# A change to a kernel

A Trainium2 kernel in Tile. Each change is traced through the code before it is run; then its result is given, and at the end why.

## The inputs

From the reference program:

~~~python
D_MODEL = 1024
BATCH = 1
SEQ = 512
DEPTH = 2
CHUNK = 64
N_META = 16
Q_BLOCK = 128
EPS = 1e-6
N_BRANCH = 4
CONV_W = D_MODEL // 4
CONV_K = 3
MLSTM_HEADS = 4
MLSTM_HEAD_DIM = D_MODEL // 16
MLSTM_W = MLSTM_HEADS * MLSTM_HEAD_DIM
S5_GROUP_CH = 16
S5_W = D_MODEL // 4
S5_GROUPS = S5_W // S5_GROUP_CH
S5_STATE = 64
S5_DT_MIN = 1e-3
S5_DT_MAX = 1e-1
S5_C_SCALE = 0.5
MLA_HEADS = 8
MLA_NOPE = 64
MLA_ROPE = 32
MLA_V = 64
MLA_Q_LORA = 3 * D_MODEL // 8
MLA_KV_LORA = D_MODEL // 4
ROPE_THETA = 10000.0
MLA_W = MLA_HEADS * MLA_V
BRANCH_WIDTHS = (CONV_W, MLSTM_W, S5_W, MLA_W)
MIX_W = CONV_W + MLSTM_W + S5_W + MLA_W
D_FF = 4 * D_MODEL
IN_SPLITS = (
    N_BRANCH * D_MODEL,
    CONV_W, CONV_W, CONV_W,
    MLSTM_W, MLSTM_W, MLSTM_W, MLSTM_W,
    MLSTM_HEADS, MLSTM_HEADS,
    S5_W,
    MLA_Q_LORA, MLA_KV_LORA, MLA_ROPE,
)
IN_W = sum(IN_SPLITS)
kernel_name = "chunk_causal_gated_hybrid_encoder"
~~~

The reference program's inputs, by name, type and shape:

~~~text
x: float32 [1, 512, 1024]
meta: float32 [16, 1024]
norm_gains: float32 [2, 4, 1024]
w_in: float32 [2, 1024, 6824]
conv_w: float32 [2, 3, 256]
mlstm_gate_b: float32 [2, 8]
mlstm_norm: float32 [2, 256]
s5_a_re: float32 [2, 16, 64]
s5_a_im: float32 [2, 16, 64]
s5_log_step: float32 [2, 16]
s5_b_re: float32 [2, 16, 64, 16]
s5_b_im: float32 [2, 16, 64, 16]
s5_c_re: float32 [2, 16, 16, 64]
s5_c_im: float32 [2, 16, 16, 64]
s5_d: float32 [2, 256]
s5_glu: float32 [2, 256, 512]
mla_q_norm: float32 [2, 384]
mla_kv_norm: float32 [2, 256]
mla_w_uq: float32 [2, 384, 768]
mla_w_ukv: float32 [2, 256, 1024]
w_branch: float32 [2, 1280, 1024]
w_out: float32 [2, 1024, 1024]
mlp_w1: float32 [2, 1024, 4096]
mlp_w2: float32 [2, 4096, 1024]
~~~

## The kernel

This version passes the check below. Parts that the changes do not touch are left out, as marked.

~~~python
import math
from contextlib import ExitStack
import numpy as np
import concourse.bass as bass
import concourse.tile as tile
from concourse import mybir
from concourse._compat import with_exitstack
F32 = mybir.dt.float32
F32R = mybir.dt.float32r
I32 = mybir.dt.int32
AF = mybir.ActivationFunctionType
ALU = mybir.AluOpType
# ... lines 13 to 16 left out
T = 528
TS = (0, 16, 144, 272, 400, 528)
KS = (0, 128, 256, 384, 512, 528)
CUT = 272
HALF = ((0, CUT), (CUT, T))
LAST = ((META, CUT), (CUT, T))
# ... lines 23 to 59 left out
C_ID, C_TRI, C_MASK, C_BONE = 0, 128, 256, 260
NCST = 262
class Model:
# ... lines 63 to 67 left out
        at = 0.0
# ... lines 69 to 101 left out
    def dma(self, out, in_):
        o, i = self.cells(out), self.cells(in_)
        t = self.queue
        if i is not None:
            t = max(t, float(i[0].max()))
        if o is not None:
            t = max(t, float(o[1].max()))
        self.queue = t + max(0.46, math.prod(out.shape) * 4 / 360e3)
        if i is not None:
            np.maximum(i[1], self.queue + 2.0, out=i[1])
        if o is not None:
            o[:] = self.queue + 2.0
        self.last = max(self.last, self.queue + 2.0)
# ... lines 115 to 117 left out
        self.pool, self.bufs, self.model, self.far = pool, bufs, model, far
    def tile(self, shape, dtype, tag=None, name=None, bufs=None):
        bufs = bufs or self.bufs
        k = {} if tag is None else {"tag": tag, "bufs": bufs}
        t = self.pool.tile(shape, dtype, name=name, **k)
        self.model.opened(t, tag or name, bufs)
        if self.far:
            self.model.psum.add(t.name)
        return t
class Engine:
    def __init__(self, eng, model, cost, note):
        self.eng, self.model, self.cost, self.note, self.t = eng, model, cost, note, 0.0
    def __getattr__(self, name):
        f = getattr(self.eng, name)
        def call(*a, **k):
# ... lines 133 to 136 left out
            by = any(hasattr(k.get(x), "offset") for x in ("scalar", "scalar1", "scalar2", "scale", "bias"))
# ... lines 138 to 153 left out
        at = int(self.t / WINDOW)
# ... lines 155 to 167 left out
    def matmul(self, out, lhsT, rhs, start, stop):
        n, m, k = math.prod(rhs.shape[1:]), math.prod(lhsT.shape[1:]), lhsT.shape[0]
        if len(rhs.shape) == 3:
            out = out.rearrange("p (a n) -> p a n", a=rhs.shape[1])
        if rhs.dtype == F32:
            cost = self.switch(self.price(2 * max(2 * n + 6, 2 * m + 8), k), out, k, m)
        else:
            cost = self.switch(self.price(max(n + 32, 2 * m), k), out, 128, 128)
        parts = [rhs] if len(rhs.shape) < 3 else [rhs[:, j] for j in range(rhs.shape[1])]
        self.model.issue(self, cost, out, (lhsT, *parts), 0.21, start)
        i = self.eng.matmul(out, lhsT=lhsT, rhs=rhs, start=start, stop=stop)
        if self.note:
            self.note(i)
# ... lines 181 to 198 left out
def trunk(ctx, tc, xT, wall, wuq, par, s5bc, cst, rot, augq, augk, out, dbg=None):
# ... lines 200 to 202 left out
    PE = Tensor(nc.tensor, model, note)
# ... lines 204 to 210 left out
    wraw = pool(name="wraw", bufs=RAW)
# ... lines 212 to 217 left out
    mxp = pool(name="mxp", bufs=3, space=bass.MemoryType.PSUM)
    acp = pool(name="acp", bufs=2, space=bass.MemoryType.PSUM)
    dr = ctx.enter_context(tc.tile_pool(name="dr", bufs=1, space=bass.MemoryType.DRAM))
# ... lines 221 to 223 left out
    def mx_t():
        return mxp.tile([128, 512], F32, tag="mx", name="mx")
# ... lines 226 to 228 left out
    long, wanted = [0], [0]
# ... lines 230 to 237 left out
    def wk_t():
        return wk.tile([128, T], F32, tag="wk", name="wk")
# ... lines 240 to 245 left out
    def acc_t(n):
        return tp.tile([128, CUT], F32, tag="acc", name="acc", bufs=3)[:, :n]
    store, kinds = {}, {}
    free = list(range(NSLOT))
    def whole(n=1):
        ps = [i // 2 for i in free if i % 2 == 0 and i + 1 in free]
        ps.sort(key=lambda p: max(free.index(2 * p), free.index(2 * p + 1)))
        return ps[:n]
    def beside(kind):
        return [i for i in free if i ^ 1 not in free and kinds[i // 2] == kind]
    def avail(kind="f"):
        return 2 * len(whole(NSLOT)) + len(beside(kind))
    class Slot:
        def __init__(self, kind="f", id=None):
            if id is None:
                ids = beside(kind) or [2 * p for p in whole()]
                assert ids, "no slot is free"
                id = ids[0]
            p = id // 2
            if id ^ 1 in free:
                store[p] = big.tile([128, 2 * SLOT], F32, tag=f"H{p}", name=f"H{p}")
                kinds[p] = kind
            assert kinds[p] == kind
            free.remove(id)
            self.id, self.pair = id, store[p]
            self.t = self.pair[:, id % 2 * SLOT:id % 2 * SLOT + SLOT]
            self.hs = [self]
        def v(self, o, a, n):
            return self.t[:, o:o + a * n].rearrange("p (a n) -> p a n", n=n)
    def two(kind):
        p = whole()
        return [Slot(kind, 2 * p[0]), Slot(kind, 2 * p[0] + 1)] if p else [Slot(kind), Slot(kind)]
    def sides():
        p, q = whole(2)
        return [2 * p, 2 * q, 2 * p + 1, 2 * q + 1]
    def release(*xs):
        for x in xs:
            free.extend(s.id for s in x.hs)
    class Wide:
        def __init__(self, n=8, kind="f"):
            self.hs, self.t, self.kind = [], [], kind
            k = -(-n // 2)
            for _ in range(k // 2):
                for s in two(kind):
                    self.more(s)
            if k % 2:
                self.more()
        def more(self, slot=None):
            self.hs.append(slot or Slot(self.kind))
            self.t.append(self.hs[-1].v(0, 2, T))
        def at(self, m, c0, c1):
            return self.t[m // 2][:, m % 2, c0:c1]
    class Tok:
        def __init__(self, n=2, ids=None, kind="r"):
            self.hs, self.t, self.ids, self.kind = [], [], ids, kind
            for _ in range(n):
                self.more()
        def more(self):
            i = len(self.hs) // 2
            c0, c1 = HALF[0 if self.ids else i]
            for s in [Slot(self.kind, k) for k in self.ids[2 * i:2 * i + 2]] if self.ids else two(self.kind):
                self.hs.append(s)
                self.t.append(s.v(0, 4, c1 - c0))
        def at(self, m, c0, c1):
            if c0 < CUT < c1:
                o, p = m % 4 * CUT + c0, self.hs[m // 4].pair
                return p.rearrange("p (a n) -> p a n", n=SLOT)[:, :, o:o + CUT - c0]
            i = c0 // CUT
            o = 0 if i == 0 else META if self.ids else 0
            return self.t[2 * i + m // 4][:, m % 4, c0 - HALF[i][0] + o:c1 - HALF[i][0] + o]
        def drop(self, i):
            free.extend(s.id for s in self.hs[2 * i:2 * i + 2])
    def r(ap):
        return ap.bitcast(F32R)
    cs = cp.tile([128, NCST], F32, name="cs")
    pr = cp.tile([128, DEPTH, NPAR], F32, name="pr")
    ones = cp.tile([128, 128], F32, name="ones")
    zeros = cp.tile([4, 1], F32, name="zeros")
    ident = cs[:, C_ID:C_ID + 128]
    tri = cs[:, C_TRI:C_TRI + 128]
# ... lines 326 to 331 stand in the diff
    def ts(out, a, s1, op0, s2=None, op1=None):
        if op1 is None:
            V.tensor_scalar(out=out, in0=a, scalar1=s1, scalar2=None, op0=op0)
        else:
            V.tensor_scalar(out=out, in0=a, scalar1=s1, scalar2=s2, op0=op0, op1=op1)
    def stt(out, a, s, b, op0, op1):
        V.scalar_tensor_tensor(out=out, in0=a, scalar=s, in1=b, op0=op0, op1=op1)
    def dma(out, in_, by=None):
        model.dma(out, in_)
        (by or nc.sync).dma_start(out=out, in_=in_)
    def act(out, a, func, **k):
        S.activation(out=out, in_=a, func=func, **k)
    def copy(out, a, scale=1.0):
        act(out, a, AF.Copy, scale=scale)
    def vcopy(out, a):
        V.tensor_copy(out, a)
    def split(hi, lo, x):
        copy(r(hi), x)
        tt(r(lo), x, hi, ALU.subtract)
    def rsqrt(v, n, rows=128):
        y = sm.tile([128, 8], F32, tag="rs_y", name="rs_y", bufs=4)[:rows, :n]
        t = sm.tile([128, 8], F32, tag="rs_t", name="rs_t", bufs=4)[:rows, :n]
        ts(y.bitcast(I32), v.bitcast(I32), 1, ALU.logical_shift_right)
        ts(y.bitcast(I32), y.bitcast(I32), -1.0, ALU.mult, float(0x5F3759DF), ALU.add)
        yield 0
        tt(t, y, y, ALU.mult)
        yield 0
        stt(t, t, -0.5, v, ALU.mult, ALU.mult)
        yield 0
        stt(y, t, 1.5, y, ALU.add, ALU.mult)
        yield 0
        k = math.sqrt(0.375)
        tt(t, y, y, ALU.mult)
        yield 0
        stt(t, t, k, v, ALU.mult, ALU.mult)
        yield 0
        stt(t, t, -1.25 / k, t, ALU.add, ALU.mult)
        yield 0
        stt(y, t, 1.875, y, ALU.add, ALU.mult)
        yield 0
        return y
    exp_busy = []
    def exp_exact(out, x, shape):
        while exp_busy:
            yield "w"
        exp_busy.append(1)
        def w(tag):
            t = sm.tile([128, 20], F32, tag=tag, name=tag, bufs=1)
            return t[:, :math.prod(shape)].rearrange("p (a b) -> p a b", b=shape[1])
        xc, k, q, p2 = w("ex_x"), w("ex_k"), w("ex_q"), w("ex_p")
        ts(xc, x, -87.0, ALU.max, 88.0, ALU.min)
        yield 0
        ts(k, xc, 1.4426950408889634, ALU.mult, MAGIC, ALU.add)
        yield 0
        ts(k, k, MAGIC, ALU.subtract)
        yield 0
        stt(xc, k, -0.693145751953125, xc, ALU.mult, ALU.add)
        yield 0
        stt(xc, k, -1.42860677e-06, xc, ALU.mult, ALU.add)
        ts(p2.bitcast(I32), k, 127.0, ALU.add, 8388608.0, ALU.mult)
        yield 0
        ts(q, xc, 1.0 / 5040, ALU.mult)
        for f in (720.0, 120.0, 24.0, 6.0, 2.0, 1.0):
            yield 0
            stt(q, q, 1.0 / f, xc, ALU.add, ALU.mult)
        yield 0
        stt(out, q, 1.0, p2, ALU.add, ALU.mult)
        exp_busy.pop()
    def chunks_of(n):
        return [(0, 0), (128, 0)] + ([(n - 128, 384 - n)] if n > 256 else [])
    def col_sums(acc, n):
        ps = mx_t()
        ch = chunks_of(n)
        for i, (o, _) in enumerate(ch):
            PE.matmul(ps[:, i:i + 1], lhsT=acc[:, o:o + 128], rhs=ones[:, 0:1], start=True, stop=True)
        return ps[:, :len(ch)]
    def rows_of(y, n):
        yield "p"
        pb = mx_t()
        for i, (o, _) in enumerate(chunks_of(n)):
            PE.transpose(pb[:, o:o + 128], y[:, i:i + 1].to_broadcast([128, 128]), ident)
        return pb[:, :n]
    def sumsq(acc, src, first, scale=1.0):
        if first:
            act(acc, src, AF.Square, scale=scale)
        else:
            sq = tq()[:, :acc.shape[1]]
            act(sq, src, AF.Square, scale=scale)
            tt(acc, acc, sq, ALU.add)
    def rnorm(acc, n, inv):
# ... lines 422 to 424 left out
        ts(v, ps, inv, ALU.mult, EPS, ALU.add)
# ... lines 426 to 436 left out
        PE.matmul(ps, lhsT=wh, rhs=xh, start=first, stop=False)
        PE.matmul(ps, lhsT=wh, rhs=xl, start=False, stop=False)
        PE.matmul(ps, lhsT=wl, rhs=xh, start=False, stop=fin)
# ... lines 440 to 454 left out
    def spawn(g, at=None):
# ... lines 456 to 467 left out
    def tick():
        rest(False)
        while True:
# ... lines 471 to 477 left out
    def room(n, kind="f"):
        spins = 0
        while avail(kind) < n:
# ... lines 481 to 486 left out
    def until(done, *es):
        spins = 0
        while not done():
# ... lines 490 to 516 left out
    def load():
        if ptr[0] < len(order):
# ... lines 519 to 521 left out
            raw = slot.t if slot else wraw.tile([128, 1024], F32, tag="raw", name="raw")
            for a in (0, 512) if ptr[0] == 0 else (0,):
                b = a + 512 if ptr[0] == 0 else n
                dma(raw[:, a:b], ap[:, a:b])
                if a < b < n:
                    dma(h3.at(1, 0, CUT), xT[:, 1, 0:CUT])
            raws[ptr[0]] = (raw, n, slot)
            ptr[0] += 1
    def cut():
        while len(part) > 1 or part and ptr[1] not in raws:
            rest(True)
        raw, n, slot = raws.pop(ptr[1])
# ... lines 534 to 539 left out
        for a in (0, 512) if ptr[1] == 0 else (0,):
            b = a + 512 if ptr[1] == 0 else n
            copy(hi[:, a:b], raw[:, a:b])
            if b < n:
                scaled(0, 0, 1, h3, XH, XL, *HALF[0])
# ... lines 545 to 561 left out
    def W(l_, u):
        assert order[ptr[2]] == (l_, u), (order[ptr[2]], l_, u)
        while ptr[1] <= min(ptr[2] + look[0], len(order) - 1):
            cut()
        while part and part[0][0] <= ptr[2] + SOON:
# ... lines 567 to 580 left out
    def scaled(l, gi, m, h, XH, XL, c0, c1):
        a, hi = h.at(m, c0, c1), XH.at(m, c0, c1)
        copy(r(hi), a, scale=gain(l, gi, m))
# ... lines 584 to 591 left out
    def stat_rows(acc, c0, c1, R):
        y = yield from rnorm(acc, c1 - c0, 1.0 / D)
        copy(R[:, c0:c1], (yield from rows_of(y, c1 - c0)))
# ... lines 595 to 598 left out
    def rnorm2(ps, keep):
# ... lines 600 to 607 left out
        ts(v, v, EPS, ALU.add)
# ... lines 609 to 612 left out
    def run(g):
        while True:
# ... lines 615 to 618 left out
    def gains_of(l, gi, dg):
        for m in range(8):
            ts(dg.v(0, 8, 128)[:, m], ident, gain(l, gi, m), ALU.mult)
            yield 0
    def finish(h, y, acc, sq, c0, keep, dg, ht, o, other):
        fs = [[ac_t(), ac_t()], [mx_t(), mx_t()]]
        def residual(g):
            for i in range(2):
                ps = mm_t()
                for k in range(4):
                    t0 = c0 + 128 * i
                    PE.transpose(ps[:, 128 * k:128 * k + 128], h.at(4 * g + k, t0, t0 + 128), ident)
                copy(ht[i].t[:, 512 * g:512 * g + 512], ps)
# ... lines 632 to 638 left out
        ps = mx_t()
# ... lines 640 to 646 left out
        while other in gens and V.t < model.due(ps[:, 0:2]):
            step(other)
        rr = run(rnorm2(ps[:, 0:2], keep))
        for g in range(2):
            for i in range(2):
                w = slice(512 * g, 512 * g + 512)
                stt(o[i].t[:, w], fs[g][i], rr[:, i:i + 1], ht[i].t[:, w], ALU.mult, ALU.add)
                dma(out[:, 2048 + 1024 * i + 512 * g:2560 + 1024 * i + 512 * g], o[i].t[:, w])
    def chain(l, gi, h, y, acc, c0, c1, keep=None, nxt=None, stat=False, store=False, then=None, got=None):
# ... lines 656 to 660 left out
        held, sq = {}, []
        for m in range(10):
# ... lines 663 to 665 left out
            if 0 < m < 9:
                a = h.at(m - 1, c0, c1)
                tt(a, a, held.pop(m - 1), ALU.add)
                if nxt:
                    copy(r(nxt[2].at(m - 1, c0, c1)), a, scale=gain(nxt[0], nxt[1], m - 1))
                if stat:
                    sq.append(tq()[:, :n] if sq else new)
                    act(sq[-1], a, AF.Square)
                if store:
                    dma(out[:, (m - 1) * 256:m * 256], a)
            if m > 1 and nxt:
                stt(r(nxt[3].at(m - 2, c0, c1)), h.at(m - 2, c0, c1), gain(nxt[0], nxt[1], m - 2),
                    nxt[2].at(m - 2, c0, c1), ALU.mult, ALU.subtract)
                got[0] += 1
            if m > 2 and stat:
                tt(new, new, sq[m - 2], ALU.add)
            yield 0
        if then:
            then(new)
    def conv(l, c, u, y, cb, yh, yl):
        yield
        def cw(k):
            return pr[:, l, P_CW + c * 3 + k:P_CW + c * 3 + k + 1]
        ts(y, u[:, 0:T], cw(0), ALU.mult)
        stt(y, u[:, 1:T + 1], cw(1), y, ALU.mult, ALU.add)
        yield 0
        stt(y, u[:, 2:T + 2], cw(2), y, ALU.mult, ALU.add)
        tt(y, y, cb, ALU.mult)
        yield 0
        copy(r(yh.at(c, 0, T)), y)
        yield
        tt(r(yl.at(c, 0, T)), y, yh.at(c, 0, T), ALU.subtract)
    def s20(tag):
        return sm.tile([128, 5, 4], F32, tag=tag, name=tag, bufs=1)
    def spread(col, nq, nqt):
        rl = tq()[0:nq, :128 * nqt]
        vcopy(rl.rearrange("p (t d) -> p t d", d=64), col.unsqueeze(2).to_broadcast([nq, 2 * nqt, 64]))
        yield
        pb = mx_t()
        for t in range(nqt):
            PE.transpose(pb[:, t * 128:t * 128 + nq], rl[:, t * 128:t * 128 + 128], ident[0:nq, 0:nq])
        return pb
    def mlstm(l, last, qk, vx, ox, ym, ready):
        pT = mx_t()
        pT3 = pT[:, :5 * 64].rearrange("p (i c) -> p i c", c=64)
        for i in range(5):
            PE.transpose(pT3[:, i, :], pk[0:64, TS[i]:TS[i] + 128], ident[0:64, 0:64])
        x, na, e, q, z = s20("m_x"), s20("m_na"), s20("m_e"), s20("m_q"), s20("m_z")
        vcopy(x, pT3[:, :, 32:36])
        ts(q, x, 0.0, ALU.min)
        stt(na, q, 2.0, x, ALU.mult, ALU.subtract)
        yield from exp_exact(e, na, (5, 4))
        yield 0
        ts(z, e, 2.0, ALU.add)
        V.reciprocal(out=z, in_=z)
        tt(z, z, e, ALU.mult)
        tt(na, z, z, ALU.mult)
        ts(e, na, 2.0 / 17, ALU.mult)
        for d in (15, 13, 11, 9, 7, 5, 3):
            stt(e, e, 2.0 / d, na, ALU.add, ALU.mult)
        stt(e, e, 2.0, z, ALU.add, ALU.mult)
        lf = s20("m_lf")
        tt(lf, q, e, ALU.subtract)
        yield
        while not ready() or avail() < 5:
            yield "w"
        rows, mb, vs = Slot(), Wide(4), [Slot(), Slot()]
        Fr, Gr, Mr = rows.t[0:4, 0:T], rows.t[0:4, T:2 * T], pk[0:4, :]
        vt = [s.v(0, 5, 192) for s in vs]
        for hi_, (c0, c1) in enumerate(HALF):
            pr_ = mx_t()
            for i in ((0, 1, 2), (3, 4))[hi_]:
                n = TS[i + 1] - TS[i]
                PE.transpose(pr_[0:4, TS[i] - c0:TS[i + 1] - c0], lf[0:n, i, :], ident[0:n, 0:n])
            V.tensor_tensor_scan(out=Fr[:, c0:c1], data0=ones[0:4, 0:1].to_broadcast([4, c1 - c0]),
                                 data1=pr_[0:4, :c1 - c0],
                                 initial=0.0 if hi_ == 0 else Fr[:, c0 - 1:c0],
                                 op0=ALU.mult, op1=ALU.add)
        tt(Gr, pk[0:4, :], Fr, ALU.subtract)
        for c in range(2):
            G.memset(vt[c][:, 4], 0.0)
        yield 0
# ... lines 748 to 753 stand in the diff
            for c in range(2):
                PE.transpose(pv_[0:n, c * 128:c * 128 + 128], vx.at(c, KS[i], KS[i + 1]), ident)
            for c in range(2):
                copy(vt[c][0:n, i, :].rearrange("p (a d) -> p a d", d=64)[:, 0:3:2],
                     pv_[0:n, c * 128:c * 128 + 128].rearrange("p (a d) -> p a d", d=64))
            yield 0
        for c in range(2):
            G.memset(vt[c][:, :, 64:128], 1.0)
        release(vx)
        yield
        pg = mx_t()
        pg3 = pg[:, :40].rearrange("p (i c) -> p i c", c=8)
        for i in range(5):
            PE.transpose(pg3[0:KS[i + 1] - KS[i], i, 0:4], Gr[:, KS[i]:KS[i + 1]], ident[0:4, 0:4])
            PE.transpose(pg3[:, i, 4:8], Fr[:, TS[i]:TS[i] + 128], ident[0:4, 0:4])
        Gc, nm, E = s20("m_Gc"), s20("m_nm"), s20("m_E")
        vcopy(Gc[:, 0:4], pg3[:, 0:4, 0:4])
# ... lines 771 to 782 stand in the diff
        for q0, q1 in ([] if last else [(0, META)]) + [(META, T)]:
            for p in range(2):
                kgs = [(0,), (1,), (2, 3, 4)] if q0 else [(0,)]
                for kg in kgs:
                    steps.append((q0, q1, p, kg, kg == kgs[0], kg == kgs[-1]))
        tails, held, late = [], [], []
        def tail(num, q0, q1, p):
            n = q1 - q0
            nqt, nq, qi0 = max(1, n // 128), min(128, n), TS.index(q0)
            while avail() < 1:
                yield "w"
            zs = Slot()
            z, dd = zs.t[:, 0:n], zs.t[:, 512:512 + n]
            for i in range(2):
                a, b_ = slice(64 * i, 64 * i + 64), slice(64 - 64 * i, 128 - 64 * i)
                tt(z[a], num[i][a, :n], ox.at(p, q0, q1)[a], ALU.mult)
                copy(dd[a], num[i][b_, :n])
            held.pop()
            yield
            while len(late) == 2:
                yield "w"
            late.append(1)
            sqs = []
            for s0 in range(0, n, 256):
                sqs.append(tq()[:, :min(256, n)])
                act(sqs[-1], z[:, s0:min(n, s0 + 256)], AF.Square)
            yield
            pc = mx_t()
            for t in range(nqt):
                for o, x, sel in ((0, sqs[t // 2][:, t % 2 * 128:][:, :nq], cs[:, C_BONE:C_BONE + 2]),
                                  (8, dd[:, t * 128:t * 128 + nq], ident[:, 0:65:64])):
                    PE.matmul(pc[0:nq, o + t * 2:o + t * 2 + 2], lhsT=x, rhs=sel, start=True, stop=True)
            ab = sm.tile([128, 8], F32, tag="m_ab", name="m_ab")[0:nq, :2 * nqt]
            dc = sm.tile([128, 8], F32, tag="m_dc", name="m_dc")[0:nq, :2 * nqt]
            v = sm.tile([128, 8], F32, tag="m_v", name="m_v")[0:nq, :2 * nqt]
            vcopy(dc, pc[0:nq, 8:8 + 2 * nqt])
            ts(v, pc[0:nq, :2 * nqt], 1.0 / 64, ALU.mult)
            stt(ab, dc, -1.0, dc, ALU.mult, ALU.max)
            yield 0
            ab3 = ab.rearrange("p (t i) -> p t i", i=2)
            while e_E in gens:
                yield "w"
            tt(ab3, ab3, E[0:nq, qi0:qi0 + nqt, 2 * p:2 * p + 2], ALU.max)
            V.reciprocal(out=ab, in_=ab)
            yield 0
            tt(v, v, ab, ALU.mult)
            tt(v, v, ab, ALU.mult)
            ts(v, v, EPS, ALU.add)
            yield 0
            rr = yield from rsqrt(v, 2 * nqt, nq)
            tt(rr, rr, ab, ALU.mult)
            yield 0
            while not ym[0]:
                if avail("r") >= 2:
                    ym[0] = Wide(2, "r"), Wide(2, "r")
                else:
                    yield "w"
            for s0 in range(0, n, 256):
                w = min(256, n - s0)
                t0, nt = s0 // 128, max(1, w // 128)
                pb = yield from spread(rr[:, 2 * t0:2 * t0 + 2 * nt], nq, nt)
                y = tq()[:, :w]
                stt(y, z[:, s0:s0 + w], pr[:, l, P_MN + p:P_MN + p + 1], pb[:, :w], ALU.mult, ALU.mult)
                hi, lo = (x.at(p, q0 + s0, q0 + s0 + w) for x in ym[0])
                copy(r(hi), y)
                yield
                tt(r(lo), y, hi, ALU.subtract)
            late.pop()
            release(zs)
        def blocks(q0, q1, kg):
            c = 0
            for kt in kg:
                s0 = max(q0, KS[kt])
                yield kt, KS[kt + 1] - KS[kt], s0, c
                c += q1 - s0
        def pv(st, Ps, num):
            q0, q1, p, kg, first, fin = st
            for kt, nk, s0, c in blocks(q0, q1, kg):
                for i in range(2):
                    PE.matmul(num[i][:, s0 - q0:q1 - q0], lhsT=vt[p][:, kt, 64 * i:64 * i + 128],
# ... lines 863 to 869 left out
        while lent[0]:
            yield "w"
        for st in steps:
            q0, q1, p, kg, first, fin = st
            subs = list(blocks(q0, q1, kg))
            if first and prev is not None:
                pv(*prev)
                prev = None
                while held:
                    yield "w"
            while long[0] or wanted[0]:
                yield "w"
            long[0] = 1
            Sp = [mx_t() for _ in range(2)]
# ... lines 884 to 892 left out
            for kt, nk, s0, c in subs:
                n, off = q1 - s0, s0 - KS[kt]
                o = min(128 - off, n)
                for i in range(2):
# ... lines 897 to 901 left out
                    if o < n:
                        act(Dt[:, o:], mb.at(h, s0 + o, q1)[0:nk], AF.Exp, bias=b)
                    tt(Dt[:, :o], mb.at(h, s0, s0 + o)[0:nk], tri[0:nk, off:off + o], ALU.add)
# ... lines 905 to 913 left out
            long[0] = 0
# ... lines 915 to 917 left out
        while any(t in gens for t in tails):
            yield "w"
        ac_use[0] -= 1
        release(mb, *vs)
    sp = {}
    def s5_params():
# ... lines 924 to 927 left out
        are, aim = pr[:, :, P_ARE:P_ARE + 8], pr[:, :, P_AIM:P_AIM + 8]
# ... lines 929 to 933 left out
        ts(k, th, 1.0 / (2 * math.pi), ALU.mult, MAGIC, ALU.add)
        ts(k, k, MAGIC, ALU.subtract)
        stt(th, k, -TWO_PI_1, th, ALU.mult, ALU.add)
        stt(th, k, -TWO_PI_2, th, ALU.mult, ALU.add)
        ts(th, th, math.pi, ALU.min, -math.pi, ALU.max)
        act(si, th, AF.Sin)
        stt(k, th, -1.0, th, ALU.mult, ALU.max)
        ts(k, k, -1.0, ALU.mult, math.pi / 2, ALU.add)
# ... lines 942 to 967 left out
        ts(xr, lre[:, 0], -1.0, ALU.add)
# ... lines 969 to 989 left out
    def cmul(ore, oim, are, aim, lre, lim, t1, t2, conj=False):
# ... lines 991 to 1000 left out
    def s5_tables(l, rc, rs_, tmp):
# ... lines 1002 to 1006 left out
        while n < NC - 1:
            m = min(n, NC - 1 - n)
            yield 0
            yield from cmul(rc[:, :, n + 1:n + 1 + m], rs_[:, :, n + 1:n + 1 + m], rc[:, :, 1:1 + m], rs_[:, :, 1:1 + m],
                 rc[:, :, n:n + 1].to_broadcast([128, 8, m]), rs_[:, :, n:n + 1].to_broadcast([128, 8, m]),
                 a3(tmp, 0, 8, m), a3(tmp, 528, 8, m))
            n += m
    def s5_build(l, gp, IR, GR, IN, BX, bc):
# ... lines 1015 to 1022 left out
        def lam(t, k):
            return t[:, 0:k, l, p0:p0 + 4].unsqueeze(3).to_broadcast([128, k, 4, 32])
        def tmp(o, k):
            return IR[:, o:o + k * 128].rearrange("p (k a n) -> p k a n", a=4, n=32)
        zre = sp["zre"][:, l, p0:p0 + 4].unsqueeze(2).to_broadcast([128, 4, 32])
        zim = sp["zim"][:, l, p0:p0 + 4].unsqueeze(2).to_broadcast([128, 4, 32])
        ts(cmi, cmi, -1.0, ALU.mult)
        yield from cmul(bre[:, :, 96:128], bim[:, :, 96:128], bmr, bmi, zre, zim, a3(IR, 0, 4, 32), a3(IR, 512, 4, 32))
        yield 0
        yield from cmul(by(BX, 0, 0, 3), by(BX, 512, 0, 3), by(BX, 0, 3, 4).to_broadcast([128, 3, 4, 32]),
             by(BX, 512, 3, 4).to_broadcast([128, 3, 4, 32]), lam(sp["rre"], 3), lam(sp["rim"], 3),
             tmp(0, 3), tmp(512, 3))
        yield 0
        yield from cmul(by(GR, 0, 0, 4), by(GR, 512, 0, 4), cmr.unsqueeze(1).to_broadcast([128, 4, 4, 32]),
             cmi.unsqueeze(1).to_broadcast([128, 4, 4, 32]), lam(sp["lre"], 4), lam(sp["lim"], 4),
             tmp(0, 4), tmp(512, 4), conj=True)
        yield
        for src, dst in ((bre, ire), (bim, iim)):
            ps = mx_t()
            for a in range(4):
                PE.transpose(ps[:, a * 128:a * 128 + 128], src[:, a], ident)
            copy(dst, ps.rearrange("p (a n) -> p a n", n=128))
            yield 0
        kp = mx_t()
        k3 = kp[:, :128].rearrange("p (a n) -> p a n", n=32)
        for a in range(4):
            PE.matmul(k3[:, a], lhsT=bre[:, a], rhs=cmr[:, a], start=True, stop=False)
            PE.matmul(k3[:, a], lhsT=bim[:, a], rhs=cmi[:, a], start=False, stop=True)
        copy(kk, k3)
        dd = tq()[:, :128].rearrange("p (a n) -> p a n", n=32)
        tt(dd[96:128], ident[96:128, 96:128].unsqueeze(1).to_broadcast([32, 4, 32]),
           pr[96:128, l, P_DT + p0:P_DT + p0 + 4].unsqueeze(2).to_broadcast([32, 4, 32]), ALU.mult)
        tt(kk[96:128], kk[96:128], dd[96:128], ALU.add)
        yield
        for tin in range(4):
            for k in range(4 - tin):
                to = tin + k
                copy(intra[32 * tin:32 * tin + 32, :, 32 * to:32 * to + 32], kk[32 * (3 - k):32 * (3 - k) + 32])
            yield 0
    def s5_ahead(l):
        while avail() < 4:
            yield "w"
        hs = [Slot() for _ in range(4)]
        T0, T1, T2, T3 = (h.t for h in hs)
        bcs = [wk_t()[:, :512] for _ in range(2)]
        for gp in range(2):
            dma(bcs[gp], s5bc[l, gp])
        for gp in range(2):
            yield
            yield from s5_build(l, gp, T0, T1, T2, T3, bcs[gp])
            yield
            for i, (t, n) in enumerate(((T0, 1024), (T1, 1024), (T2, 512))):
                dma(mats[gp, i, :, 0:n], t[:, 0:n])
        release(hs.pop())
        yield from s5_tables(l, a3(T0, 0, 8, NC), a3(T1, 0, 8, NC), T2)
        yield
        for i, t in enumerate((T0, T1)):
            dma(tabs[i], t[:, :8 * NC])
        release(*hs)
    def s5_group(l, gp, u4, yt, ready, fill, on, rc, rs_):
        p0 = gp * 4
        while avail() < (5 if gp else 6):
            yield "w"
        hs = [Slot() for _ in range(5)]
        on.append(gp)
        IR, GR, IN, BB, BX = (h.t for h in hs)
        ire, iim = a3(IR, 0, 4, 128), a3(IR, 512, 4, 128)
        gre, gim, intra = a3(GR, 0, 4, 128), a3(GR, 512, 4, 128), a3(IN, 0, 4, 128)
        wre, wim = a3(BB, 0, 4, NC), a3(BB, 4 * NC, 4, NC)
        xre, xim = a3(BX, 0, 4, NC), a3(BX, 4 * NC, 4, NC)
        if l == 0:
            if gp == 0:
                yield from s5_tables(l, rc, rs_, BX)
            bc = IN[:, 512:1024]
            dma(bc, s5bc[l, gp])
            yield
            yield from s5_build(l, gp, IR, GR, IN, BX, bc)
        else:
            if gp == 0:
                for i, t in enumerate((rc, rs_)):
                    dma(t, tabs[i].rearrange("p (a n) -> p a n", n=NC))
            for i, (t, n) in enumerate(((IR, 1024), (GR, 1024), (IN, 512))):
                dma(t[:, 0:n], mats[gp, i, :, 0:n])
            yield
        rc, rs_ = rc[:, p0:p0 + 4], rs_[:, p0:p0 + 4]
        while not ready():
            yield "w"
        if gp == 0:
            yield from fill()
# ... lines 1112 to 1117 stand in the diff
                j = 2 * a2 + a
                PE.matmul(vr[:, a], lhsT=ire[:, j], rhs=u4[:, p0 + j], start=True, stop=True)
                PE.matmul(vi[:, a], lhsT=iim[:, j], rhs=u4[:, p0 + j], start=True, stop=True)
            ta_, tb_ = a3(BX, 0, 2, NC), a3(BX, 264, 2, NC)
            tt(ta_, vr, rc[:, sl], ALU.mult)
            tt(tb_, vi, rs_[:, sl], ALU.mult)
            tt(wre[:, sl], ta_, tb_, ALU.add)
            tt(ta_, vi, rc[:, sl], ALU.mult)
            tt(tb_, vr, rs_[:, sl], ALU.mult)
            tt(wim[:, sl], ta_, tb_, ALU.subtract)
            yield 0
        for j in range(4):
            rho = sp["rho"][:, l, p0 + j:p0 + j + 1].to_broadcast([128, NC])
            for w in (wre, wim):
                V.tensor_tensor_scan(out=w[:, j], data0=rho, data1=w[:, j], initial=0.0,
                                     op0=ALU.mult, op1=ALU.add)
        V.memset(xre[:, :, 0:1], 0.0)
        V.memset(xim[:, :, 0:1], 0.0)
        yield 0
        e = NC - 1
        ta_, tb_ = a3(IR, 0, 4, e), a3(IR, 4 * e, 4, e)
        tt(ta_, wre[:, :, :e], rc[:, :, :e], ALU.mult)
        tt(tb_, wim[:, :, :e], rs_[:, :, :e], ALU.mult)
        tt(xre[:, :, 1:], ta_, tb_, ALU.subtract)
        yield 0
        tt(ta_, wim[:, :, :e], rc[:, :, :e], ALU.mult)
        tt(tb_, wre[:, :, :e], rs_[:, :, :e], ALU.mult)
        tt(xim[:, :, 1:], ta_, tb_, ALU.add)
        yield
        for a2 in range(2):
            py = mx_t()
            y3 = a3(py, 0, 2, NC)
            for a in range(2):
                j = 2 * a2 + a
                PE.matmul(y3[:, a], lhsT=intra[:, j], rhs=u4[:, p0 + j], start=True, stop=False)
                PE.matmul(y3[:, a], lhsT=gre[:, j], rhs=xre[:, j], start=False, stop=False)
                PE.matmul(y3[:, a], lhsT=gim[:, j], rhs=xim[:, j], start=False, stop=True)
            for a in range(2):
                j = 2 * a2 + a
                for tau in range(4):
                    dst = yt.at(gp, 0, T)[32 * j:32 * j + 32].rearrange("p (c t) -> p c t", t=4)[:, :, tau]
                    copy(dst, y3[32 * tau:32 * tau + 32, a])
            yield 0
        release(*hs)
    def s5(l, su, yt, y5, ready, on):
        if l == 0:
            yield from s5_params()
        while avail() < 10:
            yield "w"
        hu, ht = Slot(), [Slot(), Slot()]
        tb = [a3(h.t, 0, 8, NC) for h in ht]
        u4 = a3(hu.t, 0, 8, NC)
        u4g = u4.rearrange("p (g a) c -> p g a c", g=2)
        def fill():
            for tau in range(4):
                for a in range(4):
                    src = su.t[0][32 * a:32 * a + 32].rearrange("p g (c t) -> p g c t", t=4)[:, :, :, tau]
                    copy(u4g[32 * tau:32 * tau + 32, :, a, :], src)
                yield 0
            release(su)
        for gp in range(2):
            yield from s5_group(l, gp, u4, yt, ready, fill, on, *tb)
        release(hu, *ht)
        while avail("r") < 2:
            yield "w"
        y5[0] = Wide(2, "r"), Wide(2, "r")
        for m in range(2):
            copy(r(y5[0][0].at(m, 0, T)), yt.at(m, 0, T))
        for m in range(2):
            tt(r(y5[0][1].at(m, 0, T)), yt.at(m, 0, T), y5[0][0].at(m, 0, T), ALU.subtract)
            yield 0
        release(yt)
    def lora_norm(l, raw, nk, box, gcol, inv, halves, ready):
        while not ready() or avail("r") < nk:
            yield "w"
        box.append(Wide(2 * nk, "r"))
        y = box[0]
        for c0, c1 in halves:
            acc = acc_t(c1 - c0)
            for i in range(nk):
# ... lines 1198 to 1200 left out
            wanted[0] += 1
            while long[0]:
                yield "w"
            wanted[0] -= 1
            long[0] = 1
            R = yield from rows_of(y_, c1 - c0)
            xs = []
            for i in range(nk + 1):
                if i < nk:
                    xs.append(tq()[:, :c1 - c0])
                    stt(xs[i], raw.at(i, c0, c1), pr[:, l, gcol + i:gcol + i + 1], R, ALU.mult, ALU.mult)
                    copy(r(y.at(i, c0, c1)), xs[i])
# ... lines 1213 to 1215 left out
            long[0] = 0
# ... lines 1217 to 1226 left out
    def mla_attn(last, q3, k3_, vv, vm, joint, yq, heads):
        steps = [(p, j) for p in range(4) for j in sorted(range(last, 5), reverse=p == 3)]
        got, turn = [], [0]
        def scores(p, j):
            q0, q1 = TS[j], TS[j + 1]
            nq, kend = q1 - q0, TS[j + 1]
            banks = [mx_t(), mx_t()]
            pm = mx_t() if j == 4 else None
            segs = []
            for i in range(2):
                h = 2 * p + i
                s = [(banks[i][0:nq, 0:kend], 0, kend)] if j < 4 else \
                    [(banks[i][0:nq, 0:512], META, T), (pm[0:nq, i * 16:i * 16 + 16], 0, META)]
# ... lines 1240 to 1245 left out
            if j == 4:
                V.tensor_reduce(out=mxv[:, 2:4], in_=pm[0:nq, 0:32].rearrange("p (i n) -> p i n", n=16),
                                axis=AX.X, op=ALU.max)
                tt(mxv[:, 0:2], mxv[:, 0:2], mxv[:, 2:4], ALU.max)
            ts(mxv[:, 0:2], mxv[:, 0:2], -SC, ALU.mult)
            sums = sm.tile([128, 4], F32, tag="a_sm", name="a_sm")[0:nq]
            Ps = []
            for i in range(2):
                Pt = wk_t()
                for si, (ap, a, b) in enumerate(segs[i]):
                    act(Pt[0:nq, a:b], ap, AF.Exp, bias=mxv[:, i:i + 1], scale=SC,
# ... lines 1257 to 1263 left out
            for i in range(2):
                ts(jt[0:nq, 32 * i:32 * i + META], Ps[i][0:nq, 0:META], sums[:, i:i + 1], ALU.mult)
                if j:
                    ts(Ps[i][0:nq, META:kend], Ps[i][0:nq, META:kend], sums[:, i:i + 1], ALU.mult)
            return p, j, Ps, jt
        def flip(p, j, Ps, jt):
            nq = TS[j + 1] - TS[j]
            pts, w = [], 128 * j
            if j:
                pts = [mx_t()] * 2 if j < 3 else [mx_t(), mx_t()]
            os = [0, w if j < 3 else 0]
            ptm, om = (pts[0], 256) if j == 1 else (mx_t(), 0)
            tm = mt_t()[:, :nq]
            PE.transpose(ptm[:, om:om + nq], jt[0:nq, :], ident[0:nq, 0:nq])
            tk = []
            for i in range(2):
                for kt in range(1, j + 1):
                    c = os[i] + (kt - 1) * 128
                    PE.transpose(pts[i][:, c:c + 128], Ps[i][0:nq, TS[kt]:TS[kt + 1]], ident)
                if j > 2 or i and j:
                    t = wk_t()
                    copy(t[:, :os[i] + w], pts[i][:, :os[i] + w])
                    tk += [t] if j > 2 else [t[:, :w], t[:, w:2 * w]]
            copy(tm, ptm[:, om:om + nq])
            return p, j, tm, tk
        def pv(p, j, tm, tk):
            nq = TS[j + 1] - TS[j]
            if j == 0:
                o_t, oc = mx_t(), 0
# ... lines 1293 to 1303 left out
            if j == 0 or got[0] == 4:
                c0, c1 = (META, T) if j else (0, META)
# ... lines 1306 to 1308 left out
        while lent[0]:
            yield "w"
        for st in steps + [None, None]:
            if b is not None:
                pv(*b)
            if st is not None:
                while heads() <= st[0] or (len(yq[0]) <= st[0] // 2 and avail("r") < 2):
# ... lines 1316 to 1327 left out
    dma(pr, par)
# ... lines 1329 to 1333 left out
    dma(h3.at(0, 0, CUT), xT[:, 0, 0:CUT])
    load()
    for m in (2, 4, 6):
        dma(h3.t[m // 2][:, :, 0:CUT], xT[:, m:m + 2, 0:CUT])
# ... lines 1338 to 1340 left out
    dma(cs, cst)
    for m in range(8):
        dma(h3.at(m, CUT, T), xT[:, m, CUT:T])
    while spare:
# ... lines 1345 to 1354 left out
    def start(c, c0, c1):
        for m in range(8):
            while PE.t + 1.0 < model.due(h3.at(m, c0, c1)):
# ... lines 1358 to 1363 left out
    R = tp.tile([128, T], F32, tag="R", name="R", bufs=1)
    for m in (0, 2, 3, 4, 5, 6, 7):
        scaled(0, 0, m, h3, XH, XL, *HALF[0])
# ... lines 1367 to 1372 left out
    for m in range(8):
        sumsq(acc, h3.at(m, *HALF[0]), m == 0)
    stats[0] = spawn(stat_rows(acc, *HALF[0], R))
    chains = [None, spawn(start(1, *HALF[1]))]
    for l in range(DEPTH):
        last = l == DEPTH - 1
        QH = LAST if last else HALF
# ... lines 1380 to 1384 left out
        def flush(full):
            while pend and (full() or ripe(pend[0][0])):
# ... lines 1387 to 1402 left out
        def evac(i, ps, c0, c1, plain):
            Rr = None if plain else R[:, c0:c1]
            def put(d, ps):
                if plain:
                    copy(d, ps)
# ... lines 1408 to 1411 left out
            elif i == 0:
                put(pk[:, c0:c1], ps)
                ts(pk[:, c0:c1], pk[:, c0:c1], pr[:, l, P_GB:P_GB + 1], ALU.add)
            elif i <= 4:
# ... lines 1416 to 1418 left out
                for j in range(2 if i > 2 else 0):
# ... lines 1420 to 1422 left out
                    if plain:
                        copy(d[a], ps[a], scale=0.125)
# ... lines 1425 to 1428 left out
            elif i <= 8:
# ... lines 1430 to 1432 left out
                act(d, ps if plain else d, AF.Tanh, scale=0.5)
                ts(d, d, 0.5, ALU.mult, 0.5, ALU.add)
            else:
                c, k = (i - 9) // 3, (i - 9) % 3
                cc = take("cc", 2).at(c, c0, c1)
                if "u" not in made:
                    room(1)
                    made["u"] = Slot()
                    V.memset(made["u"].v(0, 2, T + 2)[:, :, 0:2], 0.0)
                if k == 0:
                    put(cc, ps)
                elif k == 1:
                    if not plain:
                        tt(cc, cc, Rr, ALU.mult)
                    tt(made["u"].v(0, 2, T + 2)[:, c, 2 + c0:2 + c1], ps, cc, ALU.mult)
# ... lines 1448 to 1450 left out
        def unit(w, i, c):
            c0, c1 = HALF[c]
            if l == 0 and pend and not ripe(pend[0][0]) and held("ac") < 2 and held("mm") > 2:
                kind, ps = "ac", ac_t()
            elif pend and not ripe(c) and not held("mx"):
                kind, ps = "mx", mx_t()
# ... lines 1457 to 1465 left out
        def begin(c):
            c0, c1 = HALF[c]
# ... lines 1468 to 1493 left out
        for j in range(LAG, 17):
# ... lines 1495 to 1497 left out
            if j == LAG:
                settle()
                release(*lagh[:2 * LAG - 6])
                if l:
                    release(FF)
                    for i in range(4):
                        dma(hspill[:, 2 * i:2 * i + 2], h3.t[i])
# ... lines 1505 to 1510 left out
            if first[j] in (11, 14):
# ... lines 1512 to 1516 left out
                e_cv.append(spawn(conv(l, c, made["u"].v(0, 2, T + 2)[:, c], made["cc"].at(c, 0, T),
                                       made["cb"].at(c, 0, T), *yc), 0))
# ... lines 1519 to 1521 left out
        WIDE = ((META, T),) if last else HALF
        def cut_up(c0, c1):
            return [(i, max(a, c0) - c0, min(b, c1) - c0) for i, (a, b) in enumerate(QH) if a < c1 and b > c0]
        def gate(w, dst_of):
            for c0, c1 in WIDE:
                ps = bank()[:, :c1 - c0]
                prod(ps, terms(w, 0, 8, xh, xl, c0, c1))
                for i, a, b in cut_up(c0, c1):
                    g = dst_of(i)
                    tt(g, ps[:, a:b], R[:, QH[i][0]:QH[i][1]], ALU.mult)
                    act(g, g, AF.Tanh, scale=0.5)
# ... lines 1533 to 1568 left out
        for i, cols in ((3, HALF), (4, HALF), (0, WIDE), (1, WIDE), (2, WIDE)):
            w = W(l, U_IN + 17 + i)
            for c0, c1 in cols:
                ps = bank()[:, :c1 - c0]
                prod(ps, terms(w, 0, 8, xh, xl, c0, c1))
                for j, (h0, h1) in enumerate(HALF if i > 2 else QH):
# ... lines 1575 to 1580 left out
            if i == 4:
                e_nk = spawn(lora_norm(l, rawk, 2, kvn, P_KN, 1.0 / 256, HALF, lambda: e_s5 not in gens))
# ... lines 1583 to 1587 left out
        for m in range(2):
            for c0, c1 in WIDE:
# ... lines 1590 to 1592 left out
                for _, a, e in cut_up(c0, c1):
                    sg = gt_t()[:, :e - a]
                    act(sg, pg[:, a:e], AF.Tanh, scale=0.5)
                    ts(sg, sg, 0.5, ALU.mult, 0.5, ALU.add)
# ... lines 1597 to 1610 left out
        cosT, sinT = (hv[3].t[:, T * i:T * i + T] for i in range(2))
# ... lines 1612 to 1614 left out
        dma(cosT, rot[0])
        dma(sinT, rot[1])
        for i in range(4):
            G.memset(k3_.t[i][96:128], 0.0)
            dma(k3_.t[i][96:100], augk[:, 2 * i:2 * i + 2])
        def keys():
            while PE.t < model.due(sinT):
                yield "w"
            for c0, c1 in HALF:
                t1, sw = rope(pk[64:96, c0:c1], 64, 32, c0, c1, cosT, sinT)
                tt(pk[96:128, c0:c1], t1, sw, ALU.add)
                yield 0
            for i in range(4):
                for j in range(2):
                    dma(k3_.t[i][64:96, j], pk[96:128, :])
        e_k = spawn(keys())
        w = W(l, U_UKV)
        for m in range(4):
            for c, (c0, c1) in enumerate(HALF):
                ps = (ac_t if c else mm_t)()[:, :c1 - c0]
                prod(ps, terms(w, m * 256, 2, kvn.at, lambda k, a, b_: kvn.at(2 + k, a, b_), c0, c1))
                copy(k3_.at(2 * m, c0, c1)[0:64], ps[0:64])
# ... lines 1637 to 1639 left out
        for i in range(5):
# ... lines 1641 to 1645 left out
            if i:
                copy(vv[i], ps)
            for j in range(0 if i else 2):
                copy(vm[32 * j:32 * j + META].rearrange("q (p x) -> q p x", x=128)[:, :, 64 * j:64 * j + 64],
# ... lines 1650 to 1656 left out
        for i in range(4):
            G.memset(q3.t[i][96:128], 0.0)
            dma(q3.t[i][96:100], augq[:, 2 * i:2 * i + 2])
        yq, heads, xq = ([], []), [0], [wk_t() for _ in range(2)]
        def queries():
            for j in range(2):
                for c0, c1 in QH:
# ... lines 1664 to 1666 left out
                    for i in range(4):
                        copy(q3.at(4 * j + i, c0, c1)[64:96], t1[32 * i:32 * i + 32])
                    yield 0
        for u in (2, 0, 1):
            w = W(l, U_UQ + u)
            for j in range(2):
                for c0, c1 in WIDE:
                    ps = mm_t()[:, :c1 - c0]
                    prod(ps, terms(w, j * 384, 3, cqn.at, lambda k, a, b_: cqn.at(3 + k, a, b_), c0, c1))
                    if u < 2:
                        m = 2 * u + j
                        copy(q3.at(2 * m, c0, c1)[0:64], ps[0:64])
                        vcopy(q3.at(2 * m + 1, c0, c1)[0:64], ps[64:128])
                    else:
                        copy(xq[j][:, c0:c1], ps)
# ... lines 1682 to 1704 left out
        def merged(m, c0, c1):
# ... lines 1706 to 1708 left out
            elif m % 2:
                dma(h3.t[m // 2], (hspill if l else xT)[:, m - 1:m + 1])
# ... lines 1711 to 1720 left out
        def outp(m, c, w):
# ... lines 1722 to 1724 left out
            copy(Y.at(m, c0, c1), ps, scale=0.5)
            sumsq(accs[c], ps, m == 0, scale=0.5)
# ... lines 1727 to 1766 left out
        def ups(m, w):
# ... lines 1768 to 1772 left out
            prod(ps, terms(w, 0, 8, xh, xl, META, T))
            hh, hl = hid[m % 16 // 8]
            t = wk_t()[:, :T - META]
            t3 = t.rearrange("p (a n) -> p a n", a=2)
            act(t, ps, AF.Relu)
            hi = hh.at(m % 8, META, T)
            act(r(hi), t3, AF.Square)
            tt(t, t, t, ALU.mult)
            tt(r(hl.at(m % 8, META, T)), t3, hi, ALU.subtract)
# ... lines 1782 to 1791 left out
        def square(m, c, t):
# ... lines 1793 to 1797 left out
            copy(r(hi), t)
# ... lines 1799 to 1847 left out
        def down(d, m, cs_, w):
# ... lines 1849 to 1853 left out
            if d == 0:
                copy(a, ps)
# ... lines 1856 to 1885 left out
        if not last:
# ... lines 1887 to 1889 left out
            R = tp.tile([128, T], F32, tag="R", name="R", bufs=1)
# ... lines 1891 to 1922 left out
def pack(i):
# ... lines 1924 to 1926 left out
    a["xT"] = xm.T.reshape(8, 128, T).transpose(1, 0, 2)
# ... lines 1928 to 1930 left out
    g0, c0, m0, mi0, mf0, su0, cq0, kv0, kr0 = 0, 4096, 4864, 5888, 5892, 5896, 6152, 6536, 6792
# ... lines 1932 to 1970 left out
    a["par"] = np.concatenate([
        i["norm_gains"].reshape(L, 32, 128).transpose(2, 0, 1),
        i["conv_w"].reshape(L, 3, 2, 128).transpose(3, 0, 2, 1).reshape(128, L, 6),
        gb.T[:, :, None], fm(i["mlstm_norm"], 2),
# ... lines 1975 to 1983 left out
    ang = np.arange(T, dtype=f)[:, None] * inv[None, :]
    cos, sin = np.cos(ang).astype(f).T, np.sin(ang).astype(f).T
# ... lines 1986 to 1992 left out
    t = np.arange(T) - META
    q = np.zeros((4, 8, T), f)
    k = np.zeros((4, 8, T), f)
# ... lines 1996 to 2020 left out
~~~

## The check

Each version is built for the chip and then run in the instruction-level simulator with its race detector on. The run must end, and the outputs must be finite and agree with the reference within bounds. A version can fail by a data race, a semaphore race, a deadlock, NaN or inf, wrong values, a read of memory that it has not written, or a refusal by the build. The simulator fills memory that was never written with NaN and refuses most reads of bytes that still belong to an earlier tile. Tile gives a tile its slot at its first write; tiles of one tag take their slots in the order in which the code first writes them, while other ready work may be reordered; a deadlock over slots is found when the kernel is built.

## Change 1, to the kernel above

~~~diff
--- before.py
+++ after.py
@@ -326,6 +326,7 @@
     pk = cp.tile([128, T], F32, name="pk")
     tabs = dr.tile([2, 128, 8 * NC], F32, name="tabs")
     mats = dr.tile([2, 3, 128, 1024], F32, name="mats")
+    mrow = dr.tile([4, T], F32, name="mrow")
     hspill = dr.tile([128, 8, T], F32, name="hspill")
     def tt(out, a, b, op):
         V.tensor_tensor(out=out, in0=a, in1=b, op=op)
@@ -748,6 +749,8 @@
         V.tensor_tensor_scan(out=Mr, data0=zeros.to_broadcast([4, T]), data1=Gr, initial=0.0,
                              op0=ALU.add, op1=ALU.max)
         tt(Fr, Fr, Mr, ALU.add)
+        ts(Mr, Mr, -1.0, ALU.mult)
+        dma(mrow, Mr)
         for i in range(5):
             n = KS[i + 1] - KS[i]
             pv_ = mx_t()
@@ -771,12 +774,7 @@
         vcopy(Gc[0:META, 4], pg3[0:META, 4, 0:4])
         ts(nm, pg3[:, :, 4:8], -1.0, ALU.mult)
         for h in range(4):
-            for c0, c1 in HALF:
-                pm = mx_t()
-                PE.matmul(pm[:, :c1 - c0], lhsT=ident[:, h:h + 1].to_broadcast([128, 128]),
-                          rhs=pk[:, c0:c1], start=True, stop=True)
-                copy(mb.at(h, c0, c1), pm[:, :c1 - c0], scale=-1.0)
-                yield "w"
+            dma(mb.at(h, 0, T), mrow[h:h + 1, :].to_broadcast([128, T]))
         release(rows)
         e_E = spawn(exp_exact(E, nm, (5, 4)))
         steps = []
@@ -1112,6 +1110,10 @@
             yield
         for a2 in range(2):
             sl = slice(2 * a2, 2 * a2 + 2)
+            wanted[0] += 1
+            while long[0]:
+                yield "w"
+            wanted[0] -= 1
             pvr, pvi = mx_t(), mx_t()
             vr, vi = a3(pvr, 0, 2, NC), a3(pvi, 0, 2, NC)
             for a in range(2):
~~~

### Trace

1. Hunks in order.
 - `mrow`, a DRAM tile [4, 528], is added in pool `dr`.
 - In `mlstm`, `ts(Mr, Mr, -1.0, ALU.mult)` and `dma(mrow, Mr)` are added after `Fr` is updated; they touch `pk[0:4]` and `mrow`.
 - Eight matmul/copy pairs through tag "mx", with eight yields, become four broadcast DMAs into `mb`.
 - In `s5_group`, each `a2` trip gains a gate on `long` and `wanted` before `pvr, pvi`.

2. Sign and order of Mr. `Mr = pk[0:4, :]` is the scan's output, and `tt(Fr, Fr, Mr, ALU.add)` reads it positive before the new `ts` negates it. The old fill had `lhsT=ident[:, h:h+1]` broadcast, so each of 128 output rows was pk row h, evacuated with `scale=-1.0`. For h=0 the old value is -pk[0]; the new value is row 0 of the negated Mr. For h=3 it is likewise -pk[3]. The values agree.

3. Does another reader need Mr positive? `Gr` was formed from `pk[0:4]` before the scan. `pT` transposed `pk[0:64]` earlier still. `keys()` uses rows 64 to 127. In layer 1, `put(pk[:, c0:c1], ps)` overwrites every row before use. The removed matmul was the only other printed reader, and `nm` comes from `Fr`. Nothing printed is harmed.

4. Operands. The `ts` is an in-place fp32 SBUF operation on four partitions with equal input and output patterns. `dma(mrow, Mr)` moves [4, 528] to [4, 528], SBUF to DRAM. The source `mrow[h:h+1, :].to_broadcast([128, T])` repeats one DRAM row; the Trainium skill's DMA page lets a source repeat an element, whereas a destination may not. The destination `mb.at(h, 0, T)` is `t[h // 2][:, h % 2, 0:528]`: h=0 takes columns 0..527 of the first slot, h=1 takes 528..1055, and h=3 the upper half of the second slot. Each element is named once, with partitions in dim 0.

5. DRAM round trip. Could the broadcast read start before `mrow` has landed? Two DMAs on one queue are not ordered by that queue; the skill asks for the completion semaphore. `mrow` is a tile from `dr`, the same kind of managed tile as `tabs` and `mats`, so the write-to-read dependency is tracked and its wait generated. All four rows are written by one DMA before any row is read. In layer 1 the rewrite of `mrow` must wait for layer 0's four reads, and the rewrite of `pk[0:4]` for the outgoing DMA; both are tracked accesses.

6. Coverage of `mb`. The four DMAs cover h=0..3 and all 528 columns, so `mb.at(h, s0 + o, q1)` and `mb.at(h, s0, s0 + o)` read written bytes. `release(rows)` follows the last transposes of `Gr` and `Fr`; `Mr` is not in that slot. The `mb` pairs are first written at the same place in the code, by DMA instead of ScalarE.

7. Sync queue. The mrow DMA makes the queue wait for VectorE's `ts`, and later weight loads wait behind it. Does that `ts` need a later load? Its inputs, the scan and `Gr`, come from earlier instructions, so the printed dependence runs backward in code order. It costs time and closes no visible cycle.

8. PSUM banks in `s5_group`. `mxp` has `bufs=3`. If `mlstm` holds two `Sp` banks with their readers still to be emitted, `pvr` and `pvi` would be a third and fourth; `pvi` would then wait for readers that come later. Shorter `mlstm` stepping changes the interleaving, so this matters. The gate forbids it: `while long[0]: yield "w"`. After it there is no yield between `pvr, pvi = mx_t(), mx_t()` and the last `tt` that reads them, so `s5_group` need not set `long` itself.

9. Can the gate stall for ever? `wanted` goes 0 to 1, and `mlstm` stops at `while long[0] or wanted[0]`. Its current pair ends at `long[0] = 0`; `s5` is then stepped and returns `wanted` to 0. `lora_norm` has the same gate, and both gates poll only `long`, so a raised `wanted` blocks neither. The key-side `lora_norm` awaits `e_s5 not in gens` through `ready()` before it takes `long`, so it cannot hold `long` against `s5`. Lines 884-892 and the bodies of `until` and `room` are left out; whether a driver steps only one generator there cannot be seen.

10. Removed yields. Each removed `yield "w"` followed an emitted copy and carried no counter. `exp_exact(E, nm, ...)` is spawned sooner, yet `while exp_busy` still protects its single-buffer tags, and `while e_E in gens` still guards `E` in `tail`.

11. Weighing. No certain fault appears. What remains is scheduling risk: the new gate under unseen drivers, and shifted slot timing. The riskiest new access is the broadcast read of `mrow`, closed by the tracked DRAM tile `mrow = dr.tile([4, T], ...)` written by `dma(mrow, Mr)`. The forecast is a pass.

Verdict before the run: it passes the check (chance of passing: 77 in 100).

### Result

The version passed the check.

## Why change 1 passed

A near version deadlocked:

~~~text
DeadlockException: Deadlock detected!
Tile mx_2365 (needed by I-2367, InstMatmult from kernel.py::178) is waiting for a slot of tag 'mx' (without tag= or offset=, a tile's tag is its name) of pool 'mxp' (bufs=3); all of that tag's slots are held by mx_2351, mx_2352, mx_2364.
Tile raw_2415 (needed by I-2416, InstDMACopy from kernel.py::342) is waiting for a slot of tag 'raw' (without tag= or offset=, a tile's tag is its name) of pool 'wraw' (bufs=2); all of that tag's slots are held by raw_2176, raw_2253.
If the tiles on a line above must be live at the same time, raise bufs= for their tag or give some of them another tag.
  line 2015, in kernel: with tile.TileContext(nc) as tc:
~~~

From that version to this one:

~~~diff
--- before.py
+++ after.py
@@ -1111,4 +1111,8 @@
         for a2 in range(2):
             sl = slice(2 * a2, 2 * a2 + 2)
+            wanted[0] += 1
+            while long[0]:
+                yield "w"
+            wanted[0] -= 1
             pvr, pvi = mx_t(), mx_t()
             vr, vi = a3(pvr, 0, 2, NC), a3(pvi, 0, 2, NC)
~~~

The easiest break is PSUM slot pressure under tag "mx". `mxp` is built with `bufs=3`. `mlstm` takes two banks at `Sp = [mx_t() for _ in range(2)]` and marks that span with `long[0] = 1` until `long[0] = 0`. In `s5_group`, `pvr, pvi = mx_t(), mx_t()` takes two more, and 2 + 2 exceeds 3.

The added lines keep it right: `while long[0]: yield "w"` holds `s5_group` until the pair's span ends, while `wanted[0]`, raised by the waiter, stops `mlstm` from starting another pair. After the gate nothing yields until the last `tt` reading `vr` and `vi` is emitted.

The near version differs only in lacking that gate. Its message has mx_2365, needed by I-2367, a matmult, waiting for a slot, with mx_2351, mx_2352 and mx_2364 holding all three slots. Likely the first two are the `Sp` pair, mx_2364 is `pvr` and mx_2365 is `pvi`; the message names no variables. The raw_2415 line is likely a consequence: weight buffers not released behind the stalled work.

The rule comes from the message and the code: a fourth live tile of a three-slot tag waits for a release, and here the releasing reads come later. The build found this, so no program reached a chip.

The trace in hindsight. The forecast was right. Step 8 decided it: it counted the third and fourth bank against `bufs=3` and closed the risk with the gate and the missing yield after it. 

Step 11 ranks "the broadcast read of `mrow`" as the riskiest access; the near run shows the PSUM pair was the place that broke without its guard, as step 8 had it.

Step 9 rested on left-out lines (the bodies of `until` and `room`, and part of the `Sp` span), and step 7's "no visible cycle" on printed dependences only. The pass settles both for this build: no deadlock arose. It also settles, in the simulator, the values of step 2 and the DRAM ordering of step 5. A chip run: not run.

To carry over. When a change removes yields or otherwise shifts how generators interleave, add up the tiles of one tag that two generators can hold at once against `bufs`, and, where the sum exceeds `bufs` and a flag is what keeps them apart, check that each of these takers honours the same flag, and either keeps it set or does not yield until its last read.
